# A change to a kernel

A Trainium2 kernel in raw Bass. Each change is traced through the code before it is run; then its result is given, and at the end why.

## The inputs

From the reference program:

~~~python
D_MODEL = 1024
BATCH = 1
SEQ = 256
DEPTH = 1
RWKV_WIDTH = D_MODEL // 2
RWKV_HEAD = 64
RWKV_HEADS = RWKV_WIDTH // RWKV_HEAD
DECAY_RANK = 64
AAA_RANK = 64
GATE_RANK = 128
RWKV_SPLITS = (RWKV_WIDTH, 2 * RWKV_WIDTH, 3 * RWKV_WIDTH,
               3 * RWKV_WIDTH + DECAY_RANK, 3 * RWKV_WIDTH + DECAY_RANK + AAA_RANK)
N_RWKV_COLS = 3 * RWKV_WIDTH + DECAY_RANK + AAA_RANK + GATE_RANK
LNX_EPS = 64e-5
S5_WIDTH = D_MODEL // 2
S5_GROUP = 16
S5_GROUPS = S5_WIDTH // S5_GROUP
S5_STATE = 64
STEP_MIN = 1e-3
STEP_MAX = 1e-1
N_IN_COLS = N_RWKV_COLS + S5_WIDTH + 2 * D_MODEL
D_FF = 256 * ((8 * D_MODEL // 3 + 255) // 256)
CONV_WIDTH = 3
NORM_EPS = 1e-6
DEPTH_2 = 2
CTX_LEN = 256
GRID_W = 64
GLA_HEADS = 4
GLA_KEY = D_MODEL // 2
GLA_VAL = D_MODEL
GLA_DK = GLA_KEY // GLA_HEADS
GLA_DV = GLA_VAL // GLA_HEADS
GLA_GATE_RANK = 16
GLA_TAU = 16.0
GLA_CHUNK = 64
MLA_HEADS = D_MODEL // 128
MLA_Q_RANK = 3 * D_MODEL // 8
MLA_KV_RANK = D_MODEL // 4
MLA_NOPE = 128
def setup_inputs(seed=0):
    out = dict(first_inputs(seed))
    for name, value in second_inputs(seed + 1).items():
        if name != "x":
            out[name + "_2"] = value
    return out
def setup_inputs(seed=0):
    import zlib
    import numpy as np
    out = dict(_drawn_inputs(seed))
    spreads = {}
    factors = {'b_gate': 8.0,
     'rwkv_w2': 8.0,
     'rwkv_lnx_b': 4.528,
     's5_a_re': 8.0,
     's5_b_glu': 8.0,
     'ffn_conv_b': 3.477,
     'ctx_2': 8.0,
     'c_ctx_2': 8.0,
     'b_ada_2': 6.305,
     'b_in_2': 8.0,
     'gla_wa_f_2': 8.0,
     'gla_ba_f_2': 44.443,
     'gla_wa_b_2': 8.0,
     'gla_ba_b_2': 33.67,
     'gla_norm_g_2': 8.0,
     'mla_q_norm_2': 8.0,
     'mla_kv_norm_2': 8.0,
     'mla_wuq_2': 8.0,
     'mla_wukv_2': 6.327,
     'mla_wo_2': 6.447,
     'conv_dw_2': 2.856,
     'conv_db_2': 8.0,
     'conv_ln_g_2': 35.404,
     'conv_ln_b_2': 64.0,
     'ffn_db_2': 8.0}
    for name, (base, spread) in spreads.items():
        noise = np.random.default_rng([zlib.crc32(name.encode()), seed]).standard_normal(out[name].shape)
        drawn = base * np.exp(spread * noise) if base else spread * noise
        out[name] = __import__('jax').numpy.asarray(drawn.astype(out[name].dtype))
    for name, factor in factors.items():
        out[name] = (out[name] * factor).astype(out[name].dtype)
    return out
~~~

## The kernel

This version passes the check below. Parts that the changes do not touch are left out, as marked.

~~~python
from contextlib import ExitStack
import numpy as np
import concourse.bass as bass
from concourse import mybir
P = 128
F32 = mybir.dt.float32
U32 = mybir.dt.uint32
ALU = mybir.AluOpType
ACT = mybir.ActivationFunctionType
AX_X = mybir.AxisListType.X
D = 1024
DT = D // P
TX = 256
# ... lines 14 to 25 left out
FT = FF1 // P
LAYERS = 2
GH, GDK, GDV = 4, 128, 256
# ... lines 29 to 31 left out
ALPHA = (2.0 * LAYERS) ** 0.25
CW = 31
CPAD = (CW - 1) // 2
IN0 = dict(q=0, k=512, v=1024, r=2048, f=3072, b=3088, cq=3104, ckv=3488, kr=3744, ca=3808, cg=4832, gate=5856)
PRS = 3
# ... lines 37 to 43 stand in the diff
ADA_FFN1 = ()
RING = 6
WARM = 12
SLAB = 8
BANKS = 8
ADA = 6 * D // 512
CONDW = 32 + 2 * (ADA - 1)
# ... lines 51 to 66 left out
def shape_tables():
# ... lines 68 to 78 left out
    one = np.concatenate([t[n] for n in ONE_NAMES], 1)
# ... lines 80 to 98 left out
    part = np.zeros((P, P))
    part[[64 * e + s for e in range(2) for s in swapped(64)], np.arange(P)] = 1
    return one, np.concatenate(mats + masks + [rope, twice.astype(np.float32), part.astype(np.float32)], 1)
ONE_NAMES = ["ident", "blk64", "low16 up16", "lowoff id64", "up64 upd64", "strips"]
# ... lines 103 to 106 left out
TWO_TURN = TWO_ROPE + 2 * TX
TWO_COLS = TWO_TURN + 2 * P
# ... lines 109 to 145 left out
PARAMS = param_specs()
# ... lines 147 to 150 left out
        self.tag, self.l, self.up, self.down, self.hn, self.src, self.ready = tag, l, up, down, n // 2, src, ready
        self.z, self.zz, self.u, self.turns, self.down_turns, self.wsum, self.part = z, zz, u, turns, down_turns, wsum, part
# ... lines 153 to 169 left out
        self.hn, self.wsum, self.part, self.seq = hn, wsum, part, seq
    def before(self, key, back=1):
        i = self.seq.index(key) - back
        return self.seq[i] if i >= 0 else None
class Steps:
    def __init__(self, sem, table):
        self.sem, self.table, self.n = sem, table, 0
    def step(self, name=None):
        self.n += 1
        if name is not None:
            self.table[name] = (self.sem, self.n)
        return 1
def build(nc, t_in, out, known):
    table, stream, slab_last, job_of, slab_at = {}, [], {}, {}, {}
    ctx = ExitStack()
    with ctx:
        total = 53200
        sb = ctx.enter_context(nc.sbuf_tensor("sb", [P, total], F32))
        ps = ctx.enter_context(nc.psum_tensor("ps", [P, BANKS, 512], F32))
        sem = lambda n: ctx.enter_context(nc.semaphore(n))
# ... lines 190 to 196 stand in the diff
            return a.rearrange("p a b c -> p (a b c)")
        def flat(a):
            return a.rearrange("p a b -> p (a b)")
        def alloc(*shape):
            n = int(np.prod(shape))
            a = sb[:, top[0]:top[0] + n]
            top[0] += n
            assert top[0] <= total, top[0]
            if len(shape) == 2:
                a = a.rearrange("p (a b) -> p a b", b=shape[1])
            elif len(shape) == 3:
                a = a.rearrange("p (a b c) -> p a b c", b=shape[1], c=shape[2])
            return a
        ring = alloc(RING, SLAB, P)
        par = alloc(len(PARAMS))
        one = alloc(len(ONE_NAMES), P)
        C = {n: one[:, i, :] for i, n in enumerate(ONE_NAMES)}
# ... lines 214 to 216 left out
        mod = alloc(LAYERS, 48, 2)
# ... lines 218 to 220 left out
        coef = alloc(LAYERS * 2, 2 * DT, 2)
        cond = alloc(DT, CONDW)
        base_top = top[0]
        def pc(key, i=0, n=1):
            c = PCOL[(key, i)] if (key, i) in PCOL else PCOL[key + (i,)]
            return par[:, c:c + n]
        pe = act = ve = po = None
        names = dict(loaded, V=vector_steps, A=scalar_steps, G=pool_steps, T=tensor_jobs)
        T, A, V, G = (Steps(x, table) for x in "TAVG")
# ... lines 230 to 233 left out
        def at(step):
            return step_of(step)[1]
# ... lines 236 to 247 left out
        rows1 = alloc(ROWS_1)
# ... lines 249 to 309 left out
        H = alloc(DT, 512)
        b2_mark = top[0]
        two = alloc(TWO_COLS)
# ... lines 313 to 382 left out
        u2 = alloc(FT, 512)
# ... lines 384 to 386 left out
        ffn2 = [Ffn(("f2", l), l, "ffn_wup_2", "ffn_wdown_2", w, H, ("A", ("H", l, 1, DT - 1)), z2_of[l], None, u2,
# ... lines 388 to 394 left out
        after_qk, o_at, rg_at = e_top + GH * 9 * P, e_top + 12288, e_top + 16384
        in_src, in_pairs, out_src, gate_src, out_pairs, conv_src, mix_src, mix_pairs = [], [], [], [], [], [], [], []
        for l, w in enumerate((512, TX)):
# ... lines 398 to 401 left out
            out_src.append(Source(("out", l), w // 2, lambda k: O[:, k, :], O, turns_at(rg_at, w // 2)))
            out_pairs.append(Pairs(w // 2, sums_at(b2_mark + 8960), parts_at(b2_mark + 8960 + 3072, w // 2),
# ... lines 404 to 406 left out
            mix_pairs.append(Pairs(w // 2, sums_at(b2_mark + 8960), parts_at(b2_mark + 8960 + 3072, w // 2),
                                   [("cp", l, m) for m in (2, 4, 6)] + [("wp", l, m) for m in (2, 4, 6)]))
        after_turns = e_top + 7168 + 16 * TX
        glu_pairs = [Pairs(w // 2, [area(a, 3, 4, P) for a in (e_top + 7168 - 4 * P - 3 * 4 * P, e_top - 896)], parts_at(after_turns, w // 2),
                           ([("up2", l, m) for m in range(6)] + [("cqp", l, 0), ("up2", l, 6), ("ckvp", l, 0), ("up2", l, 7)]) if l == 0
# ... lines 412 to 417 stand in the diff
        mo_src = Source(("mo", 0), TX, lambda k: mO[:, k, :], mO, turns_at(mla_at + 4096, TX))
        mo_pairs = Pairs(TX, [area(mla_at + 18432, 3, 4, P), area(mla_at + 8192, 3, 4, P)], parts_at(mla_at + 10240, TX),
# ... lines 420 to 423 left out
        cl_squares = [lnS, lnq[:, 0], lnq[:, 1]] + [sb[:, mla_at + 4096 + i * 512:mla_at + 4608 + i * 512] for i in range(4)] + [gtc[:, DT - 1]]
# ... lines 425 to 430 left out
        def open_job(key, hold=False):
            while jobs[0] % BANKS in held:
                jobs[0] += 1
            b = jobs[0] % BANKS
            jobs[0] += 1
            if hold:
                held.add(b)
            if b in bank_job:
                pe.wait_ge(*step_of(("free", bank_job[b])))
            bank_job[b] = key
            job_of[key] = b
            return ps[:, b, :]
# ... lines 443 to 448 left out
        def slab_done(ins, last):
            if open_slabs and not last:
                s = open_slabs.pop()
                slab_last[s] = ("slab", s)
                ins.then_inc(tensor_jobs, T.step(("slab", s)))
# ... lines 454 to 462 left out
        def tile4(name, l, r0, c):
# ... lines 464 to 468 left out
            first = tile(name, l, r0, c)
# ... lines 470 to 506 left out
        def t_up_blocks(f, m):
            key, hn = f.key(m), f.hn
            src = lambda r, c: lambda k: f.src[:, 4 * r + k, f.cols(c)]
            turn = lambda i: lambda k: f.turns[:, i, k, :]
            a11, a12 = block_row((key, 1), f.up, f.l, 0, 4, m * P)
            b = open_job((key, "b"))[:, 0:hn]
            part_product(b, a11, src(0, 0), True).then_inc(tensor_jobs, T.step(("job", (key, "P1"))))
# ... lines 514 to 519 left out
            part_product(c, sums[0], turn(0), True).then_inc(tensor_jobs, T.step(("job", (key, "P5"))))
            pe.wait_ge(vector_steps, at(("S2", key)))
            pe.wait_ge(scalar_steps, at(("P1", key)))
            part_product(b, sums[1], turn(1), False).then_inc(tensor_jobs, T.step(("job", (key, "P6"))))
            a = open_job((key, "a"))[:, 0:hn]
            part_product(a, a12, src(1, 0), True).then_inc(tensor_jobs, T.step(("job", (key, "a"))))
            pe.wait_ge(vector_steps, at(("S3", key)))
            pe.wait_ge(scalar_steps, at(("P6", key)))
            part_product(b, a21, turn(2), False).then_inc(tensor_jobs, T.step(("job", (key, "P7"))))
            pe.wait_ge(vector_steps, at(("S4", key)))
            pe.wait_ge(scalar_steps, at(("P5", key)))
            part_product(c, sums[2], src(1, 1), False).then_inc(tensor_jobs, T.step(("job", (key, "c"))))
            pe.wait_ge(scalar_steps, at(("P7", key)))
            part_product(b, a22, turn(3), False).then_inc(tensor_jobs, close_job((key, "b")))
# ... lines 534 to 559 left out
        def v_up_parts(f, m):
# ... lines 561 to 570 left out
            ve.tensor_tensor(f.z(e, 0, 1), f.part[:, 2, :], bank((key, "c"))[:, 0:f.hn], ALU.add).then_inc(vector_steps, V.step(("C12", key)))
# ... lines 572 to 580 left out
        def t_pair(g, key, s, name, l, c1, c2, ready=None, first=False, product=part_product):
            hn, x = g.hn, g.seq.index(key) % 2
            src = lambda r, c: lambda k: s.block(r, c, k)
            turn = lambda i: lambda k: s.turns[:, i, k, :]
# ... lines 585 to 588 left out
            product(b, a11, src(0, 0), True).then_inc(tensor_jobs, T.step(("job", (key, "P1"))))
# ... lines 590 to 595 left out
            product(c, sums[0], turn(0), True).then_inc(tensor_jobs, T.step(("job", (key, "P5"))))
            pe.wait_ge(vector_steps, at(("S2", key)))
            pe.wait_ge(scalar_steps, at(("P1", key)))
            product(b, sums[1], turn(1), False).then_inc(tensor_jobs, T.step(("job", (key, "P6"))))
            a = open_job((key, "a"))[:, 0:hn]
            product(a, a12, src(1, 0), True).then_inc(tensor_jobs, T.step(("job", (key, "a"))))
            pe.wait_ge(vector_steps, at(("S3", key)))
            pe.wait_ge(scalar_steps, at(("P6", key)))
            product(b, a21, turn(2), False).then_inc(tensor_jobs, T.step(("job", (key, "P7"))))
            pe.wait_ge(vector_steps, at(("S4", key)))
            pe.wait_ge(scalar_steps, at(("P5", key)))
            product(c, sums[2], src(1, 1), False).then_inc(tensor_jobs, T.step(("job", (key, "c"))))
            pe.wait_ge(scalar_steps, at(("P7", key)))
            product(b, a22, turn(3), False).then_inc(tensor_jobs, close_job((key, "b")))
# ... lines 610 to 624 left out
        def a_pair_part(g, key, i, scale=1.0, bias=None):
# ... lines 626 to 637 left out
        def v_pair_parts(g, key, dst, scale=1.0, view=lambda x: x, then=None):
            for name, m, c, part_, job, bk in (("C11", 0, 0, 0, "a", "a"), ("C22", 1, 1, 1, None, None), ("C12", 0, 1, 2, "c", "c")):
                if job is None:
                    ve.wait_ge(scalar_steps, at(("P7", key)))
                    ve.tensor_tensor(dst(m, c), view(g.part[:, 1, :]), view(g.part[:, 3, :]), ALU.add).then_inc(vector_steps, V.step((name, key)))
                else:
# ... lines 644 to 646 left out
                    if scale == 1.0:
                        ve.tensor_tensor(dst(m, c), view(g.part[:, part_, :]), src, ALU.add).then_inc(vector_steps, V.step((name, key)))
# ... lines 649 to 654 left out
        def t_down_blocks(f, p):
            o, hn = {}, f.hn
            for j, (k0, half) in enumerate(DOWN):
# ... lines 658 to 662 left out
                turn = lambda i: lambda k: f.down_turns[:, i, 4 * j + k, :]
                u = lambda q, c: lambda k: f.u[:, k0 + q * half + k, f.cols(c)]
                by = {"P1": (a11, u(0, 0), None), "P2": (a12, u(1, 0), None), "P6": (sums[1], turn(0), "S2"), "P5": (sums[0], u(0, 1), "S1"),
                      "P3": (sums[2], u(1, 1), "S4"), "P7": (a21, turn(1), "S3"), "P4": (a22, turn(2), None)}
                for n_, bk, x in DOWN_BANKS:
# ... lines 668 to 678 left out
                    elif j == 2 and (x == 1 or n_ in ("P3", "P7")):
                        ins.then_inc(tensor_jobs, T.step(("job", (f.tag, "dn", p, bk))))
# ... lines 681 to 693 left out
                    ve.wait_ge(vector_steps, V.n)
                    ve.tensor_tensor(t[:, 2, i, :], hi[:, x], t[:, 0, i, :], ALU.subtract).then_inc(vector_steps, V.step((f.tag, "down_turns", j)))
# ... lines 696 to 704 stand in the diff
                ve.wait_ge(tensor_jobs, at(("job", key)))
                return bank(key)[:, x * f.hn:(x + 1) * f.hn]
# ... lines 707 to 711 left out
            def block(m, c, a, b, bk):
# ... lines 713 to 715 left out
                if store is not None:
# ... lines 717 to 733 left out
        def project(key, name, l, ms, kt, rhs, n, ready=None):
# ... lines 735 to 743 left out
        def project_halves(jobs_, name, l, ready):
            o = [open_job(key) for key, _ in jobs_]
            w = [[tile(name, l, k * P, c) for _, c in jobs_] for k in range(DT)]
            for c in (1, 0):
                cols = slice(c * TX, (c + 1) * TX)
                for k in range(DT):
                    pe.wait_ge(*step_of(ready(k, c)))
                    for j, (key, _) in enumerate(jobs_):
                        ins = pe.matmul(o[j][:, cols], w[k][j], H[:, k, cols], start=(k == 0), stop=(k == DT - 1), skip_group_check=True)
                        if k == DT - 1 and c == 0:
                            ins.then_inc(tensor_jobs, T.step(("job", key)) if j < len(jobs_) - 1 else close_job(key))
        def project_across(jobs_, name, l, kt, rhs, n, ready):
            o = [open_job(key) for key, _ in jobs_]
            for k in range(kt):
                pe.wait_ge(*step_of(ready(k)))
                for j, (key, ms) in enumerate(jobs_):
# ... lines 760 to 763 left out
                    if k == kt - 1:
                        ins.then_inc(tensor_jobs, T.step(("job", key)) if j < len(jobs_) - 1 else close_job(key))
        def bank(key):
            return ps[:, job_of[key], :]
        def ones_sum(key, src, kt, n, stat="ones"):
# ... lines 769 to 796 left out
        def v_norm(tag, src, dst, gain, resid=None):
# ... lines 798 to 1008 left out
        def t_chain():
            for s, (res, lh, rh, who) in enumerate(CHAIN):
                if s == len(CHAIN) // 2:
                    more_ada()
                for e in range(2):
# ... lines 1014 to 1019 left out
                    for u in range(8):
                        for to in HALVES:
                            by = C["id64"][to, :] if rh is None else mats(e, rh)[to, u, :]
# ... lines 1023 to 1199 left out
        def v_s5a():
# ... lines 1201 to 1270 left out
            for k in range(8):
# ... lines 1272 to 1275 left out
                c0, s0, c1, s1 = rot[:, 0, :, 0:d], rot[:, 1, :, 0:d], rot[:, 0, :, d:2 * d], rot[:, 1, :, d:2 * d]
# ... lines 1277 to 1437 left out
        def a_ffn1():
            act.wait_ge(tensor_jobs, at(("job", ("up", 0))))
            act.wait_ge(vector_steps, at("zf_pads"))
            o = bank(("up", 0)).rearrange("p (a b) -> p a b", b=TX)
            act.copy(zf[0][:, :, 2:TX + 2], o).then_inc(scalar_steps, A.step(("free", ("up", 0))))
# ... lines 1443 to 1513 left out
            table[("cv", m)] = table[("u1", m)]
# ... lines 1515 to 1532 stand in the diff
            pe.wait_ge(scalar_steps, at(("free", ("ada", l))))
            o = open_job(("adt", l))
            for i in range(4):
                ins = pe.matmul(o[:, 2 * ADA * i:2 * ADA * (i + 1)], mrow[:, i * P:(i + 1) * P], C["strips"][:, 0:2 * ADA],
                                start=True, stop=True)
            ins.then_inc(tensor_jobs, close_job(("adt", l)))
        def a_ada(l):
            act.wait_ge(tensor_jobs, at(("job", ("ada_group", l, ADA - 1))))
# ... lines 1541 to 1555 stand in the diff
            cols = slice(c * TX, (c + 1) * TX)
            for k in ks:
                act.activation(H[:, k, cols], X[:, k, cols], ACT.Identity, bias=mod[:, 0, k, c:c + 1],
                               scale=mod[:, 0, DT + k, c:c + 1]).then_inc(scalar_steps, A.step(("Hc", 0, 0, k, c)))
                table[("H", 0, 0, k)] = table[("Hc", 0, 0, k, c)]
        def a_mod(l, part, n, ready):
            act.wait_ge(vector_steps, at(("mod", l)))
            for k in range(DT):
                act.wait_ge(*step_of(ready(k)))
                for c in range(n // TX):
                    act.activation(H[:, k, c * TX:(c + 1) * TX], X[:, k, c * TX:(c + 1) * TX], ACT.Identity,
                                   bias=mod[:, l, 3 * part * DT + k, c:c + 1],
                                   scale=mod[:, l, (3 * part + 1) * DT + k, c:c + 1]).then_inc(scalar_steps, A.step(("H", l, part, k)))
        def hr(n):
            return lambda k: H[:, k, 0:n]
        def t_gla_in(l, n):
# ... lines 1572 to 1588 left out
            for j in range(4):
                t_pair(g, ("vp", l, j), s, "w_in_2", l, IN0["v"] + 2 * j * P, IN0["v"] + (2 * j + 1) * P, product=turned_product)
# ... lines 1591 to 1595 left out
        def a_gla_in(l, n):
            g = in_pairs[l]
            for m in range(2):
                act.wait_ge(tensor_jobs, at(("job", ("k", l, m))))
# ... lines 1600 to 1605 stand in the diff
            act.wait_ge(tensor_jobs, at(("job", (key, "b"))))
            act.activation(kT[:, 3, 0:TX], bank((key, "b"))[:, 0:TX], ACT.Identity, bias=b[1]).then_inc(scalar_steps, A.step(("free", (key, "b"))))
# ... lines 1608 to 1638 left out
        def v_gla_in(l, n):
# ... lines 1640 to 1643 left out
            pair_sums(g, 0)
            if l:
# ... lines 1646 to 1656 stand in the diff
                    ve.tensor_scalar(qT[:, m + 1, 0:TX], bank((key, "b"))[:, 0:TX], pc(("b_in", l, "q"), m + 1), scale,
                                     ALU.add, ALU.mult).then_inc(vector_steps, V.step(("free", (key, "b"))))
# ... lines 1659 to 1664 left out
            if l == 0:
                v_gate2(l, "c")
# ... lines 1667 to 1672 stand in the diff
                ve.wait_ge(vector_steps, V.n)
                cols = slice(2 * j * P, (2 * j + 2) * P)
                ve.tensor_tensor(vt[:, :, cols], vt[:, :, cols], v_bias[:, cols].unsqueeze(1).to_broadcast([P, 4, 2 * P]), ALU.add).then_inc(vector_steps, V.step(("vt", l, j)))
# ... lines 1676 to 1717 left out
            def step(i):
                cols = gate_tmp(ph)[:, i * w:(i + 1) * w]
                if i == 0:
                    both_tables()
                act.wait_ge(scalar_steps, A.n)
                act.activation(cols, cols, ACT.Exp, scale=-1.0).then_inc(scalar_steps, A.step())
                act.wait_ge(scalar_steps, A.n)
                act.activation(cols, cols, ACT.Ln, bias=eps_col[:, 2:3]).then_inc(scalar_steps, A.step(("lsg", l, ph)))
# ... lines 1726 to 1767 left out
                ins.then_inc(tensor_jobs, close_job(("D", l, u, "cs"[w])))
# ... lines 1769 to 1778 left out
                ins.then_inc(tensor_jobs, close_job(("at", l, u, "d")))
# ... lines 1780 to 1795 left out
                    ins.then_inc(tensor_jobs, close_job(("at", l, u, j)))
# ... lines 1797 to 1851 left out
        def t_ctx_D(s):
# ... lines 1853 to 1858 left out
            ins.then_inc(tensor_jobs, close_job(("D", 1, s, "s")))
            o = open_job(("D", 1, s, "t"))
            c0 = P - 32 if d == 0 else 0
            for hd in range(GH):
                ins = pe.matmul(o[:, hd * 32:(hd + 1) * 32], gl[:, d, tt % 2, hd * P:(hd + 1) * P], mrows(d)[:, c0:c0 + 32], start=True, stop=True)
            ins.then_inc(tensor_jobs, close_job(("D", 1, s, "t")))
# ... lines 1865 to 1874 left out
                ins.then_inc(tensor_jobs, close_job(("D", 1, y, "cs"[w])))
# ... lines 1876 to 1880 left out
            ins.then_inc(tensor_jobs, close_job(("at", 1, y, "d")))
# ... lines 1882 to 1897 left out
                ins.then_inc(tensor_jobs, close_job(("at", 1, y, j)))
# ... lines 1899 to 1980 left out
            act.activation(tile_decay[:, s, :], bank(("D", 1, s, "t"))[:, 0:P].rearrange("p (a b) -> p a b", b=32)[:, :, 31 if d == 0 else 0],
                           ACT.Exp, scale=-1.0 / 16).then_inc(scalar_steps, A.step(("free", ("D", 1, s, "t"))))
# ... lines 1983 to 2169 left out
        def p_own_prod(y):
            d, tt = UNITS_1[y][2:4]
            tok = slice(tt * P, (tt + 1) * P)
            if y == 4:
                po.wait_ge(tensor_jobs, at(("job", (("vp", 1, 3), "b"))))
            else:
                po.wait_ge(tensor_jobs, at(("job", ("at", 1, y - 1, 2))))
            for lev in range(LEVELS):
                po.wait_ge(scalar_steps, at(("E", 1, y, lev)))
# ... lines 2179 to 2185 stand in the diff
            if l == 0:
                more_ada(ADA_FILL.get(place, 0))
        def a_fill(l, place):
            for m in R_FILL[l].get(place, ()):
                a_r(l, 512 if l == 0 else TX, m)
        def a_gla_cum(l, u, ph, i, d, tt):
# ... lines 2192 to 2196 left out
            if need_o:
                if u > 0 and needs(l, *list(units(l))[u - 1][0:2])[0]:
# ... lines 2199 to 2268 left out
        def p_gla_prod(l, u, ph, i, d, tt):
            if needs(l, ph, i)[0]:
                tok = slice(tt * P, (tt + 1) * P)
                po.wait_ge(scalar_steps, at(("free", ("k", l, 3))))
                if u > 0 and needs(l, *list(units(l))[u - 1][0:2])[0]:
                    po.wait_ge(tensor_jobs, at(("job", ("at", l, u - 1, 2))))
                for lev in range(LEVELS):
                    po.wait_ge(scalar_steps, at(("E", l, u, lev)))
# ... lines 2277 to 2324 left out
        def v_gla_S(l, u, ph, i, d, tt):
            if needs(l, ph, i)[1]:
# ... lines 2327 to 2333 left out
                nxt = ("c", 1) if (ph, i) == ("c", 0) else (("x", 0) if (ph, i) == ("c", 1) else ("x", 1))
# ... lines 2335 to 2375 left out
            project(("r", l, m), "w_in_2", l, [IN0["r"] + m * P], DT, hr(n), n)
        def a_r(l, n, m):
# ... lines 2378 to 2383 stand in the diff
            for hd in range(GH):
                pe.wait_ge(scalar_steps, at(("osq", l, hd)))
# ... lines 2386 to 2412 left out
        def a_branch_0(l, n):
# ... lines 2414 to 2417 left out
            for key in g.seq:
                kind, _, m = key
# ... lines 2420 to 2443 left out
        def v_branch_0(l, n):
            g, hn = out_pairs[l], n // 2
            for i, key in enumerate(g.seq):
# ... lines 2447 to 2449 left out
                kind, _, m = key
# ... lines 2451 to 2474 left out
        def a_branch(l, n, b, gbuf, first=0):
# ... lines 2476 to 2485 left out
        def a_branch_1(l, n):
            g, hn, late = mo_pairs, n // 2, None
            for key in g.seq:
                kind, _, m = key
# ... lines 2490 to 2507 left out
        def v_branch_1(l, n, done):
            g, hn = mo_pairs, n // 2
            ve.wait_ge(tensor_jobs, at(("job", ("mo", l, MH - 1))))
            for i, key in enumerate(g.seq):
                kind, _, m = key
# ... lines 2513 to 2617 left out
        def t_kr(l):
            o = open_job(("kr", l))
            turn = two[:, TWO_TURN:TWO_TURN + P]
            pe.matmul(o, turn[64:128, :], lr[64:128, :], start=True, stop=True).then_inc(tensor_jobs, close_job(("kr", l)))
        def t_mla_in_first(l, n):
            g, s = glu_pairs[l], gate_src[l]
            for key in g.seq:
                kind, _, m = key
# ... lines 2626 to 2755 left out
        def rope(x, turned, key, name=None):
# ... lines 2757 to 2896 left out
        def a_mla_exp(l, n, hd, qt, k0):
# ... lines 2898 to 2902 left out
            act.activation(pr[s][:, k0:512], bank(("sc", l, hd, qt))[:, k0:512], ACT.Exp, bias=smx[:, s, 1:2], scale=MLA_SCALE,
                                  accum_out=smx[:, s, 2:3]).then_inc(scalar_steps, A.step(("ex", l, hd, qt)))
# ... lines 2905 to 3105 left out
        def t_branch_c_first(l, n):
            for key in cg_pairs.seq:
                kind, _, m = key
# ... lines 3109 to 3268 left out
        def a_ln_close_halves(tag, nxt, ks):
# ... lines 3270 to 3283 left out
            def modulate(k, c):
                act.wait_ge(vector_steps, at((tag, "nrm", k, c)))
                act.activation(H[:, k, half(c)], X[:, k, half(c)], ACT.Identity, bias=a[:, DT + k, c:c + 1],
                               scale=a[:, k, c:c + 1]).then_inc(scalar_steps, A.step(("Hc", *nxt, k, c)))
# ... lines 3288 to 3323 left out
        def a_ln_close(tag, n, nxt, ks=range(DT)):
# ... lines 3325 to 3334 left out
            if nxt is None:
                for k in range(DT):
                    act.wait_ge(vector_steps, at((tag, "nrm", k)))
                    act.activation(X[:, k, 0:n], X[:, k, 0:n], ACT.Identity, bias=pc(("ln2_b", LAYERS - 1), k),
                                   scale=pc(("ln2_g", LAYERS - 1), k)).then_inc(scalar_steps, A.step((tag, "out", k)))
                return
            a = coef[:, 2 * nxt[0] + nxt[1]]
            for k in range(DT):
                act.wait_ge(vector_steps, at((tag, "nrm", k)))
                for c in range(n // TX):
                    cols = slice(c * TX, (c + 1) * TX)
# ... lines 3346 to 3358 stand in the diff
            paired = jobname == "wo2"
# ... lines 3360 to 3370 stand in the diff
                def resid(e, c):
                    ve.wait_ge(vector_steps, V.n)
                    x = X[:, m + e, c * hn:(c + 1) * hn]
                    ve.scalar_tensor_tensor(out=x, in0=gct[:, e, c * hn:(c + 1) * hn], scalar=mod[:, l, gate * DT + m + e, col(c):col(c) + 1],
                                            in1=x, op0=ALU.mult, op1=ALU.add).then_inc(vector_steps, V.step())
                v_pair_parts(g, key, lambda e, c: gct[:, e, c * hn:(c + 1) * hn], then=resid)
                if first_done is not None:
# ... lines 3378 to 3380 left out
                ve.scalar_tensor_tensor(out=x, in0=bank((key, "b"))[:, 0:hn], scalar=mod[:, l, gate * DT + m + 1, 0:1],
# ... lines 3382 to 3398 left out
            def block_resid(m, c):
# ... lines 3400 to 3403 left out
                ve.scalar_tensor_tensor(out=x, in0=f.part[:, 2, :], scalar=gain_, in1=x, op0=ALU.mult, op1=ALU.add).then_inc(vector_steps, V.step())
# ... lines 3405 to 3461 left out
            if n == 512:
                sum_squares(range(1, DT - 2))
                if paired:
                    def first():
# ... lines 3466 to 3519 left out
        def v_late_affine(tag, n, gain, beta, nxt):
            for k in range(DT):
                ve.wait_ge(scalar_steps, at(("H", *nxt, k)))
                v_affine(tag, Xk, n, gain, beta, k)
        def v_affine(tag, buf, n, gain, beta, k):
            ve.wait_ge(vector_steps, at((tag, "nrm", k)))
            ve.tensor_scalar(buf(k)[:, 0:n], buf(k)[:, 0:n], pc(gain, k), pc(beta, k), ALU.mult, ALU.add).then_inc(vector_steps, V.step((tag, "out", k)))
# ... lines 3527 to 3534 stand in the diff
            for m in (2, 4, 6):
                t_pair(mix_pairs[l], ("wp", l, m), mix_src[l], "w_out_2", l, m * P, (m + 1) * P, first=(m == 2))
                if m == PIVOT:
                    t_ln_pivot(("l1", l), n)
        def v_resid(l, n, jobname, gate, m):
            ve.wait_ge(tensor_jobs, at(("job", (jobname, l, m))))
            for c in range(n // TX):
                ve.scalar_tensor_tensor(out=X[:, m, c * TX:(c + 1) * TX], in0=bank((jobname, l, m))[:, c * TX:(c + 1) * TX],
                                                scalar=mod[:, l, gate * DT + m, c:c + 1], in1=X[:, m, c * TX:(c + 1) * TX],
# ... lines 3544 to 3573 left out
        def a_ffn2(l, n):
# ... lines 3575 to 3589 left out
            else:
                for m in range(FT):
                    a_up2(l, n, m)
                    if l == 0 and m == ADA_OUT_2:
                        a_ada(1)
# ... lines 3595 to 3600 stand in the diff
                act.wait_ge(vector_steps, at(("u2", l, m - 2)))
            for g in range(2):
# ... lines 3603 to 3610 left out
        def a_center2(l, n, m):
            e, c = m % 2, n // TX
            if m >= 2:
                act.wait_ge(vector_steps, at(("u2", l, m - 2)))
            act.wait_ge(vector_steps, at(("C12", ffn2[l].key(m))))
            act.wait_ge(scalar_steps, at(("free", (ffn2[l].key(m), "b"))))
# ... lines 3617 to 3619 left out
        def a_silu2(l, n, m):
            act.wait_ge(vector_steps, at(("cz", l, m)))
            act.activation(zb2[m % 2][:, 0, 0:n], zb2[m % 2][:, 0, 0:n], ACT.Silu).then_inc(scalar_steps, A.step(("si", l, m)))
# ... lines 3623 to 3661 left out
        def v_conv2(l, n, m):
# ... lines 3663 to 3670 left out
            table[(("f2", l), "cz", m)] = table[("cz", l, m)]
        def v_mul2(l, n, m):
            ve.wait_ge(scalar_steps, at(("si", l, m)))
# ... lines 3674 to 3680 stand in the diff
            nonlocal pe
            pe = tensor
# ... lines 3683 to 3741 left out
        def _(scalar):
# ... lines 3743 to 3746 left out
            act.wait_ge(loaded["par"], at("loaded_par"))
# ... lines 3748 to 3796 left out
        def _(vector):
# ... lines 3798 to 3804 left out
            ve.wait_ge(loaded["par"], at("loaded_par"))
            ve.wait_ge(loaded["x0"], at("loaded_x0"))
            ve.wait_ge(loaded["x1"], at("loaded_x1"))
# ... lines 3808 to 3863 left out
        def _(gpsimd):
            nonlocal po
            po = gpsimd
            po.wait_ge(loaded["par"], at("loaded_par"))
            po.dma_start(flat(cond), t_in["cond"]).then_inc(loaded["cond"], 16)
            po.dma_start(flat_of(s5b), t_in["s5b"]).then_inc(loaded["s5"], 16)
            po.dma_start(flat_of(s5c), t_in["s5c"]).then_inc(loaded["s5"], 16)
            po.wait_ge(vector_steps, at(("free", ("ys", 3))))
            po.dma_start(rows1, t_in["rows1"]).then_inc(loaded["rows1"], 16)
            po.wait_ge(vector_steps, at("rwkv_done"))
            po.dma_start(X[:, :, TX:512], t_in["ctx"]).then_inc(loaded["ctx"], 16)
            po.wait_ge(vector_steps, at(("b2_free", 0)))
            for l in range(LAYERS):
                if l:
                    po.wait_ge(vector_steps, at(("b2_free", l)))
                po.dma_start(rowsl, t_in["rowsl"][l]).then_inc(loaded["rowsl%d" % l], 16)
# ... lines 3880 to 3891 stand in the diff
                sp.dma_start(xT[:, 4 * e:4 * e + 4, :], t_in["x"][:, 4 * e:4 * e + 4, :]).then_inc(loaded["x%d" % e], 16)
            sp.dma_start(par, t_in["par"]).then_inc(loaded["par"], 16)
            n_slabs = (len(stream) + SLAB - 1) // SLAB
            for s in range(n_slabs):
                if s >= RING:
                    sp.wait_ge(tensor_jobs, at(slab_last[s - RING]))
                sp.dma_start(ring[:, s % RING, :, :], t_in["w"][s]).then_inc(slab_loaded[s % RING], 16)
                if s == 2:
                    sp.dma_start(one, t_in["one"]).then_inc(loaded["one"], 16)
            for a, b in ((0, 4), (4, 6), (6, DT)):
                sp.wait_ge(scalar_steps, at((("l2", LAYERS - 1), "out", b - 1)))
# ... lines 3903 to 3905 left out
def _layout(inputs, stream):
# ... lines 3907 to 3911 left out
    cond = np.zeros((P, DT, CONDW), f)
    cond[:, :, 2 * ADA - 2:2 * ADA] = np.stack([a["c_2"][0], a["c_ctx_2"]], 1).reshape(DT, P, 2).transpose(1, 0, 2)
    m["cond"] = cond.reshape(P, CONDW * DT)
    one, two = shape_tables()
    m["one"], m["two"] = one.reshape(P, len(ONE_NAMES), P), two
    par = np.zeros((P, len(PARAMS)), f)
    flat = {}
    for i, (key, name, l, ch) in enumerate(PARAMS):
# ... lines 3920 to 3923 left out
        par[keep, i] = v[[ch[p] for p in keep]]
# ... lines 3925 to 3927 left out
    rows1 = np.zeros((P, ROWS_1), f)
# ... lines 3929 to 3932 left out
    for n in ("b", "c"):
        t = np.zeros((2, S5_TILES, P, 32), f)
        for r, part in enumerate(("re", "im")):
            w = a[f"s5_{n}_{part}"][0]
            if n == "c":
                w = w.transpose(0, 2, 1)
            w = w.reshape(S5_TILES, 2, 64, 16)
            for e in range(2):
                t[r, :, e * 64:(e + 1) * 64, e * 16:(e + 1) * 16] = w[:, e]
        m["s5" + n] = np.ascontiguousarray(t.transpose(2, 0, 1, 3)).reshape(P, -1)
    rowsl = np.zeros((LAYERS, P, 512), f)
    rowsl[:, 0:16] = a["gla_wa_f_2"]
    rowsl[:, 32:48] = a["gla_wa_b_2"]
    rowsl[:, 16] = a["gla_ba_f_2"]
# ... lines 3947 to 3952 stand in the diff
        if t is None:
            continue
# ... lines 3955 to 3959 left out
            dst[:, keep] = src[r0:r0 + P, [SPECIAL[c][p] for p in keep]]
        else:
# ... lines 3962 to 3968 stand in the diff
    shapes = dict(_SHAPES, w=(n_slabs, P, SLAB, P))
    t_in = {n: nc.dram_tensor(f"in_{n}", s, F32, kind="ExternalInput").ap() for n, s in shapes.items()}
    out = nc.dram_tensor("out_xt", (P, DT, TX), F32, kind="ExternalOutput").ap()
    stream, table = build(nc, t_in, out, known)
    return nc, stream, table
def kernel(**inputs):
# ... lines 3975 to 3977 left out
    _, stream, table = make(new, {}, 1024)
    nc, stream, _ = make(new, table, len(stream) // SLAB)
# ... lines 3980 to 3983 left out
~~~

## The check

Each version is built for the chip and then run in the instruction-level simulator with its race detector on. The run must end, and the outputs must be finite and agree with the reference within bounds. A version can fail by a data race, a semaphore race, a deadlock, NaN or inf, wrong values, a read of memory that it has not written, or a refusal by the build. The simulator fills memory that was never written with NaN and refuses most reads of bytes that still belong to an earlier tile. The race detector takes semaphore waits and drains, with what follows from them, as order. Queue order serves between TensorE's matmuls and transposes, except in the row-tile case below; on another engine it does not order a compute instruction's write after an earlier compute instruction's read, whatever the distance. It also counts as data races, when nothing orders them, two engines on one PSUM bank and 32-partition quadrant, reads included; two matmuls from different row tiles of one tiling mode into one bank and quadrant; and two Pool instructions in which different Q7 cores both read or both write the same 16 partitions, the cores being counted from each operand's start partition. A wait on an engine's compute instruction covers its earlier compute instructions. Most reads of SBUF or PSUM bytes last written under another tensor's name are refused, padding included.

## Change 1, to the kernel above

~~~diff
--- before.py
+++ after.py
@@ -37,7 +37,11 @@
 GATES_AHEAD = 3
 ADA_OUT = 17
 ADA_OUT_2 = 2
-ADA_HEADS = (2, 5)
+ADA_HEADS = (3,)
+ADA_COLUMNS = list(range(16, 32)) + list(range(16))
+ADA_EARLY = 16
+ADA_BY_PE = [list(range(6 * D // 512)), list(range(8, 6 * D // 512))]
+ROW_BUFS = (3, 4)
 BLOCKED = ('f1', 'l0', 'l1')
 DOWN = [(0, 4), (8, 4), (16, 3)]
 DOWN_BANKS = [("P1", "A", 0), ("P2", "A", 1), ("P6", "B", 0), ("P5", "B", 1), ("P3", "C", 0), ("P7", "D", 0), ("P4", "E", 0)]
@@ -190,7 +194,8 @@
         vector_steps, scalar_steps, pool_steps = sem("vector_steps"), sem("scalar_steps"), sem("pool_steps")
         tensor_jobs = sem("tensor_jobs")
         slab_loaded = [sem(f"slab_loaded{i}") for i in range(RING)]
-        loaded = {n: sem("loaded_" + n) for n in ("x0", "x1", "par", "one", "rows1", "s5", "two0", "two1", "rowsl0", "rowsl1", "cond", "ctx")}
+        loaded = {n: sem("loaded_" + n) for n in ("x0", "x1", "par", "one", "rows1", "s5", "two0", "two1", "rowsl0", "rowsl1", "cond", "ctx", "crow0", "crow1")}
+        column_loaded = [sem(f"column_loaded{i}") for i in range(4)]
         out_stored = sem("out_stored")
         top = [0]
         def flat_of(a):
@@ -412,6 +417,11 @@
                            else [("cqp", l, 0)] + [("up2", l, m) for m in range(2, DT)])
                      for l, w in enumerate((512, TX))]
         gate_pair = [area(e_top + 2048 + i * 1024, 1, 2, 512)[:, 0] for i in range(2)]
+        flat_area = lambda at_, *shape: sb[:, at_:at_ + int(np.prod(shape))].rearrange("p (a b) -> p a b", b=shape[1])
+        ffn_at = b2_mark + FT * 512
+        cond_rows = [flat_area(rg_at, 1, D), flat_area(ffn_at, 2, D)]
+        column_bufs = [flat_area(rg_at + D, 3, D), flat_area(base_top, 4, D)]
+        product_out = sb[:, ffn_at + 2 * D:ffn_at + 3 * D]
         mla_at = b2_mark + 8960
         head_gates = [gtm, gtmp]
         head_src = Source(("gate1", 0), TX, lambda k: H[:, k, :], H, turns_at(mla_at, TX))
@@ -696,9 +706,17 @@
         def v_down_parts(f, p, dst, store=None, first_done=None):
             if p == 0:
                 down_sums(f, 1)
+            by_columns = f.tag == ("f2", 0)
+            if by_columns and p in (1, 2):
+                v_columns(2)
             for q in (3 * p + 2, 3 * p + 3):
                 if q < 12:
                     down_sums(f, q)
+                if by_columns and q == 3 * p + 2:
+                    v_columns(3)
+            if by_columns and p == 3:
+                v_columns_bias(0, 16, 2)
+                f.columns_done()
             got = {n_: ((f.tag, "dn", p, bk), x) for n_, bk, x in DOWN_BANKS}
             def ps_of(n_):
                 key, x = got[n_]
@@ -1515,18 +1533,20 @@
         def t_ada(l, j):
             if (l, j) == (0, 0):
                 pe.wait_ge(scalar_steps, at("cond"))
-            o = open_job(("ada", l), hold=True) if j == 0 else ps[:, job_of[("ada", l)], :]
+            first = j == ADA_BY_PE[l][0]
+            o = open_job(("ada", l), hold=True) if first else ps[:, job_of[("ada", l)], :]
             c0 = 2 * (ADA - 1 - j)
             for k in range(DT):
                 w = tile4("w_ada_2", l, k * P, j * 512)
                 q = 32 * (k % 4)
-                ins = pe.matmul(o[q:q + 32, :], cond[:, k, c0:c0 + 32], w, start=(j == 0 and k < 4), stop=(j == ADA - 1 and k >= 4),
+                ins = pe.matmul(o[q:q + 32, :], cond[:, k, c0:c0 + 32], w, start=(first and k < 4), stop=(j == ADA - 1 and k >= 4),
                                 skip_group_check=True)
             ins.then_inc(tensor_jobs, close_job(("ada_group", l, j)))
         ada_done = [0]
         def more_ada(n=1):
             for _ in range(n):
-                t_ada(ada_done[0] // ADA, ada_done[0] % ADA)
+                l, j = [(l, j) for l in range(LAYERS) for j in ADA_BY_PE[l]][ada_done[0]]
+                t_ada(l, j)
                 ada_done[0] += 1
         def t_ada_tr(l):
             held.discard(job_of[("ada", l)])
@@ -1541,15 +1561,58 @@
             act.copy(mrow, bank(("ada", l))).then_inc(scalar_steps, A.step(("free", ("ada", l))))
         def v_ada_tr(l):
             ve.wait_ge(tensor_jobs, at(("job", ("adt", l))))
+            j0 = ADA_BY_PE[l][0]
             for i in range(4):
-                m_ = mod[:, l].rearrange("p (j i) c -> p j i c", i=4)[:, :, i, :]
-                b = pc(("b_ada", l), 0, 48).rearrange("p (j i) -> p j i", i=4)[:, :, i:i + 1].to_broadcast([P, ADA, 2])
-                ve.tensor_tensor(m_, bank(("adt", l))[:, 2 * ADA * i:2 * ADA * (i + 1)].rearrange("p (j c) -> p j c", c=2), b,
+                m_ = mod[:, l].rearrange("p (j i) c -> p j i c", i=4)[:, j0:, i, :]
+                b = pc(("b_ada", l), 0, 48).rearrange("p (j i) -> p j i", i=4)[:, j0:, i:i + 1].to_broadcast([P, ADA - j0, 2])
+                ve.tensor_tensor(m_, bank(("adt", l))[:, 2 * ADA * i:2 * ADA * (i + 1)].rearrange("p (j c) -> p j c", c=2)[:, j0:], b,
                                  ALU.add).then_inc(vector_steps, V.step(("free", ("adt", l))))
             ve.wait_ge(vector_steps, V.n)
-            for part in range(2):
+            for part in range(l, 2):
                 a0 = (3 * part + 1) * DT
                 ve.tensor_scalar(mod[:, l, a0:a0 + DT, :], mod[:, l, a0:a0 + DT, :], 1.0, None, ALU.add).then_inc(vector_steps, V.step(("mod", l)))
+        def column_buf(i):
+            e = int(i >= ADA_EARLY)
+            q = i - e * ADA_EARLY
+            b = q % ROW_BUFS[e]
+            return e, b, q // ROW_BUFS[e] + (len(range(b, ADA_EARLY, ROW_BUFS[0])) if e and b < ROW_BUFS[0] else 0)
+        def p_columns(e):
+            first = e * ADA_EARLY
+            for i in range(first, ADA_EARLY if e == 0 else len(ADA_COLUMNS)):
+                _, b, _ = column_buf(i)
+                if i - first >= ROW_BUFS[e]:
+                    po.wait_ge(vector_steps, at(("column", i - ROW_BUFS[e])))
+                po.dma_start(column_bufs[e][:, b, :], t_in["wa"][i]).then_inc(column_loaded[b], 16)
+        def p_cond_rows(e):
+            for c in range(1 + e):
+                po.dma_start(cond_rows[e][:, c, :], t_in["crow"][c]).then_inc(loaded["crow%d" % e], 16)
+        def a_cond_rows(e):
+            act.wait_ge(loaded["crow%d" % e], at("loaded_crow%d" % e))
+            for c in range(1 + e):
+                act.activation(cond_rows[e][:, c, :], cond_rows[e][:, c, :], ACT.Silu).then_inc(scalar_steps, A.step(("crow", e)))
+        column_next = [0]
+        def v_columns(n):
+            for i in range(column_next[0], column_next[0] + n):
+                e, b, turn = column_buf(i)
+                a, w = ADA_COLUMNS[i], column_bufs[e][:, b, :]
+                ve.wait_ge(scalar_steps, at(("crow", e)))
+                ve.wait_ge(column_loaded[b], 16 * (turn + 1))
+                if e:
+                    if i > ADA_EARLY:
+                        ve.wait_ge(vector_steps, at(("product", i - 1)))
+                    ve.scalar_tensor_tensor(out=product_out, in0=w, scalar=1.0, in1=cond_rows[e][:, 1, :], op0=ALU.mult, op1=ALU.mult,
+                                            accum_out=mod[:, 1, a, 1:2]).then_inc(vector_steps, V.step(("product", i)))
+                    ve.wait_ge(vector_steps, at(("product", i)))
+                ve.scalar_tensor_tensor(out=w, in0=w, scalar=1.0, in1=cond_rows[e][:, 0, :], op0=ALU.mult, op1=ALU.mult,
+                                        accum_out=mod[:, 1, a, 0:1]).then_inc(vector_steps, V.step(("column", i)))
+            column_next[0] += n
+        def v_columns_bias(a0, a1, c):
+            ve.wait_ge(vector_steps, V.n)
+            ve.tensor_tensor(mod[:, 1, a0:a1, 0:c], mod[:, 1, a0:a1, 0:c], pc(("b_ada", 1), a0, a1 - a0).unsqueeze(2).to_broadcast([P, a1 - a0, c]),
+                             ALU.add).then_inc(vector_steps, V.step())
+            if a0 == 0:
+                ve.wait_ge(vector_steps, V.n)
+                ve.tensor_scalar(mod[:, 1, DT:2 * DT, :], mod[:, 1, DT:2 * DT, :], 1.0, None, ALU.add).then_inc(vector_steps, V.step())
         def a_mod_half(c, ks):
             act.wait_ge(vector_steps, at(("mod", 0)))
             act.wait_ge(loaded["ctx"], at("loaded_ctx"))
@@ -1600,6 +1663,8 @@
                 if m == 0:
                     act.wait_ge(vector_steps, at(("b2_free", l)))
                 act.activation(kT[:, m, :], bank(("k", l, m)), ACT.Identity, bias=pc(("b_in", l, "k"), m)).then_inc(scalar_steps, A.step(("free", ("k", l, m))))
+            if l == 0:
+                a_cond_rows(0)
             key, b = ("kp", l, 2), [pc(("b_in", l, "k"), m) for m in (2, 3)]
             for i, bias in enumerate((b[0], None, b[0], b[1])):
                 a_pair_part(g, key, i, bias=bias)
@@ -1646,11 +1711,14 @@
                 v_late_affine(("l2", l - 1), TX, ("ln2_g", l - 1), ("ln2_b", l - 1), (l, 0))
             pair_sums(g, 1)
             v_pair_parts(g, ("kp", l, 2), lambda m, c: kT[:, 2 + m, c * TX:(c + 1) * TX])
+            if l == 0:
+                v_columns(3)
             i = 1
             for m in range(0, 4, 2):
                 if n == 512:
                     i += 1
                     pair_sums(g, i)
+                    v_columns(3)
                     key = ("qp", l, m)
                     v_pair_parts(g, key, lambda e, c: qT[:, m + e, c * TX:(c + 1) * TX], scale=scale)
                     ve.wait_ge(tensor_jobs, at(("job", (key, "b"))))
@@ -1667,6 +1735,10 @@
             ve.wait_ge(*step_of("loaded_rowsl%d" % l))
             for j in range(4):
                 pair_sums(g, i + 1 + j)
+                if l == 0:
+                    v_columns((1, 2, 2, 2)[j])
+                    if j == 3:
+                        v_columns_bias(16, 32, 1)
                 key = ("vp", l, j)
                 v_pair_parts(g, key, lambda m, c: vt[:, 2 * c:2 * c + 2, (2 * j + m) * P:(2 * j + m + 1) * P], view=token_pairs)
                 ve.wait_ge(scalar_steps, at(("free", (key, "b"))))
@@ -2179,7 +2251,7 @@
                 po.tensor_tensor(halves(QK[:, :, lev, :], lev, d), halves(kT[:, :, tok], lev, d), halves(E[:, :, lev, :], lev, d),
                                  ALU.mult).then_inc(pool_steps, G.step(("Kp", 1, y, lev)))
         R_FILL = [{"start": (0,), 0: (1,), 1: (2,), 2: (3,), 3: (4,), 4: (5,), 5: (6,), 6: (7,)}, {"start": (0,), 0: (1,), 2: (2, 3), 4: (4,), 5: (5,), 6: (6,), 7: (7,)}]
-        ADA_FILL = {"start": 2, 1: 1, 2: 1, 3: 1, 4: 1, 5: 1, 6: 1}
+        ADA_FILL = {"start": 2}
         def t_fill(l, place):
             for m in R_FILL[l].get(place, ()):
                 t_r(l, 512 if l == 0 else TX, m)
@@ -2378,6 +2450,8 @@
             act.wait_ge(tensor_jobs, at(("job", ("r", l, m))))
             if m == 4:
                 act.wait_ge(vector_steps, at(("gl", l, "x")))
+            if (l, m) == (0, 0):
+                act.wait_ge(vector_steps, at(("column", ADA_EARLY - 1)))
             act.activation(rg[:, m, 0:n], bank(("r", l, m))[:, 0:n], ACT.Silu, bias=pc(("b_in", l, "r"), m)).then_inc(scalar_steps, A.step(("free", ("r", l, m))))
         def t_gla_out(l, n):
             t_gate(l, n, 0, 0 if l else 1)
@@ -3346,13 +3420,15 @@
                     act.activation(H[:, k, cols], X[:, k, cols], ACT.Identity, bias=a[:, DT + k, c:c + 1],
                                    scale=a[:, k, c:c + 1]).then_inc(scalar_steps, A.step(("H", *nxt, k)))
         def v_coef(l, part, gain, beta):
+            w = 1 if (l, part) == (1, 1) else 2
             a = coef[:, 2 * l + part]
-            up = mod[:, l, (3 * part + 1) * DT:(3 * part + 2) * DT, :]
-            by = lambda key: pc(key, 0, DT).unsqueeze(2).to_broadcast([P, DT, 2])
-            ve.tensor_tensor(a[:, 0:DT, :], up, by(gain), ALU.mult).then_inc(vector_steps, V.step())
-            ve.tensor_tensor(a[:, DT:2 * DT, :], up, by(beta), ALU.mult).then_inc(vector_steps, V.step())
-            ve.wait_ge(vector_steps, V.n)
-            ve.tensor_tensor(a[:, DT:2 * DT, :], a[:, DT:2 * DT, :], mod[:, l, 3 * part * DT:(3 * part + 1) * DT, :], ALU.add).then_inc(vector_steps, V.step(("coef", l, part)))
+            up = mod[:, l, (3 * part + 1) * DT:(3 * part + 2) * DT, 0:w]
+            by = lambda key: pc(key, 0, DT).unsqueeze(2).to_broadcast([P, DT, w])
+            ve.wait_ge(vector_steps, V.n)
+            ve.tensor_tensor(a[:, 0:DT, 0:w], up, by(gain), ALU.mult).then_inc(vector_steps, V.step())
+            ve.tensor_tensor(a[:, DT:2 * DT, 0:w], up, by(beta), ALU.mult).then_inc(vector_steps, V.step())
+            ve.wait_ge(vector_steps, V.n)
+            ve.tensor_tensor(a[:, DT:2 * DT, 0:w], a[:, DT:2 * DT, 0:w], mod[:, l, 3 * part * DT:(3 * part + 1) * DT, 0:w], ALU.add).then_inc(vector_steps, V.step(("coef", l, part)))
         def part_of(gate):
             return gate // 3
         def v_ln_close(l, n, jobname, gate, tag, gain, beta, nxt):
@@ -3360,11 +3436,15 @@
             if paired:
                 g, hn = mix_pairs[l], n // 2
                 v_turns(mix_src[l])
-            if nxt is not None:
+            def next_coef():
                 v_coef(*nxt, gain, beta)
                 ve.wait_ge(vector_steps, V.n)
                 for key in (gain, beta):
                     ve.tensor_scalar(pc(key, 0, DT), pc(key, 0, DT), ALPHA, None, ALU.mult).then_inc(vector_steps, V.step())
+            if nxt == (1, 0):
+                ffn2[0].columns_done = next_coef
+            elif nxt is not None:
+                next_coef()
             def out_pair(m, first_done=None):
                 key = ("wp", l, m)
                 col = lambda c: c if n == 512 else 0
@@ -3527,8 +3607,6 @@
         def Xk(k):
             return X[:, k, :]
         def t_wout(l, n):
-            if l == 0:
-                more_ada()
             for m in range(2):
                 project(("wo2", l, m), "w_out_2", l, [m * P], DT, lambda k: Y[:, k, 0:n], n,
                         ready=(lambda k: ("Y", l, 2, k)) if m == 0 else None)
@@ -3595,6 +3673,8 @@
                     if m >= 1:
                         a_silu2(l, n, m - 1)
             a_silu2(l, n, FT - 1)
+            if l == 0:
+                a_cond_rows(1)
         def a_up2(l, n, m):
             e, c = m % 2, n // TX
             if m >= 2:
@@ -3674,7 +3754,7 @@
             ve.wait_ge(vector_steps, V.n)
             ve.tensor_tensor(u2[:, m, 0:n], zb2[m % 2][:, 0, 0:n], zb2[m % 2][:, 1, 0:n], ALU.mult).then_inc(vector_steps, V.step(("u2", l, m)))
         for n_, s_ in loaded.items():
-            known_val = {"s5": 32, "rowsl0": 32, "rowsl1": 32, "cond": 16}.get(n_, 16)
+            known_val = {"s5": 32, "rowsl0": 32, "rowsl1": 32, "cond": 16, "crow1": 32}.get(n_, 16)
             table["loaded_" + n_] = (n_, known_val)
         @block.tensor
         def _(tensor):
@@ -3880,12 +3960,18 @@
                 po.dma_start(v_bias, t_in["v_bias"][l]).then_inc(loaded["rowsl%d" % l], 16)
                 po.dma_start(two, t_in["two"]).then_inc(loaded["two%d" % l], 16)
                 if l == 0:
+                    p_cond_rows(0)
+                    p_columns(0)
                     for u, unit_ in enumerate(units(l)):
                         p_gla_prod(l, u, *unit_)
                 else:
                     for y in range(4, 8):
                         p_own_prod(y)
                 p_pads(l)
+                if l == 0:
+                    po.wait_ge(vector_steps, at(("u2", 0, FT - 1)))
+                    p_cond_rows(1)
+                    p_columns(1)
         @block.sync
         def _(sp):
             for e in range(2):
@@ -3947,6 +4033,8 @@
     rowsl[:, 48] = a["gla_ba_b_2"]
     m["rowsl"] = rowsl
     m["v_bias"] = np.ascontiguousarray(np.broadcast_to(a["b_in_2"][:, None, IN0["v"]:IN0["v"] + 1024], (LAYERS, P, 1024)))
+    m["crow"] = np.ascontiguousarray(np.broadcast_to(np.stack([a["c_2"][0], a["c_ctx_2"]])[:, None, :], (2, P, D)))
+    m["wa"] = np.ascontiguousarray(a["w_ada_2"][1].T.reshape(-1, P, D)[ADA_COLUMNS])
     n_slabs = len(stream) // SLAB
     w = np.zeros((n_slabs, P, SLAB, P), f)
     for i, t in enumerate(stream):
@@ -3962,7 +4050,7 @@
             dst[:] = src[r0:r0 + P, c:c + P]
     m["w"] = w
     return m
-_SHAPES = dict(x=(P, DT, TX), ctx=(P, DT, TX), cond=(P, CONDW * DT), one=(P, len(ONE_NAMES), P), two=(P, TWO_COLS), par=(P, len(PARAMS)),
+_SHAPES = dict(wa=(len(ADA_COLUMNS), P, D), crow=(2, P, D), x=(P, DT, TX), ctx=(P, DT, TX), cond=(P, CONDW * DT), one=(P, len(ONE_NAMES), P), two=(P, TWO_COLS), par=(P, len(PARAMS)),
                rows1=(P, ROWS_1), s5b=(P, 2 * S5_TILES * 32), s5c=(P, 2 * S5_TILES * 32), rowsl=(LAYERS, P, 512), v_bias=(LAYERS, P, 1024))
 def make(new, known, n_slabs):
     nc = new()
~~~

### Trace

1. Hunks in order.
- Constants: `ADA_HEADS` drops to one entry; `ADA_COLUMNS`, `ADA_EARLY = 16`, `ADA_BY_PE` and `ROW_BUFS` are new.
- Semaphores `crow0`, `crow1` and four `column_loaded`.
- SBUF views `cond_rows`, `column_bufs` and `product_out`, laid over existing space.
- `v_down_parts` gains column work for tag `("f2", 0)`.
- `t_ada`, `more_ada` and `v_ada_tr` handle only groups 8..11 of layer 1.
- New helpers `p_columns`, `a_cond_rows`, `v_columns` and `v_columns_bias`.
- Calls to them in `a_gla_in`, `v_gla_in`, `a_ffn2` and the Pool block.
- `ADA_FILL` is cut, one `more_ada` is removed from `t_wout`, and `a_r` gains a wait.
- `v_coef` gets a width; for nxt (1, 0) the coefficients move into `columns_done`.
- Host arrays `wa` and `crow`.

2. Do the matmul groups still add up? `ADA_BY_PE` has 12 + 4 = 16 entries, against 24 before. Removed calls: six in `ADA_FILL`, one in `t_wout`, one in `ADA_HEADS` if each entry is one call. That is eight, and 24 - 8 = 16. The place of the heads' calls is not printed; the total agrees.

3. Layer 1 in `t_ada`: `first` is j == 8, so the bank is opened and held there. For j = 8 `c0 = 6`, so the data columns 22 and 23 of `cond` land on rows 16 and 17. k = 0..3 start four quadrants, writing all 512 columns; later groups add. Rows for j < 8 receive zeros, so `act.copy(mrow, ...)` reads written PSUM. `start` also needs `k < 4`, so k = 4..7 accumulate. `v_ada_tr(1)` writes modulation columns 32..47 and adds 1 to 32..39 only, through `range(l, 2)`. No overlap with the Vector columns 0..31.

4. Number of Vector columns. In `v_gla_in` at layer 0: 3, then 3 for each of m = 0 and 2, giving 9; then 1 + 2 + 2 + 2 gives 16. These are modulation columns 16..31. In the down parts: p = 0 gives 3 (q = 2); p = 1 and p = 2 give 2 + 3 each; p = 3 gives 3 (q = 11). Sum 16, for columns 0..15. The bias follows after the last in both places. If layer 1 ran with n == 512, `ADA_COLUMNS[32]` would fail, but the widths `(512, TX)` enumerated over l make layer 1's n equal to TX.

5. Semaphore values. For e = 0, slots 0, 1, 2 take 6, 5 and 5 loads. For i = 16, slot 0 has turn 0 + 6, so the wait is 112, after 96. For i = 19, slot 3 has turn 0 and waits 16. For i = 20, slot 0 has turn 7 and waits 128. For i = 31, b = 3, turn 3, wait 64. Each slot has one DMA in flight: the refill waits on `("column", i - ROW_BUFS[e])`, and that Vector step follows the wait on the earlier load. `crow1` takes two DMAs and is awaited at its full total, 32, which leaves no intermediate value to be met early. A semaphore race does not arise.

6. Hazards within `v_columns`. In the late phase the product reads w, then column i waits for product i and overwrites w in place; the next product waits for product i - 1 before rewriting `product_out`. For i = 16, the first write of `product_out` follows `("crow", 1)`, which follows the DMA, which Pool issues after `("u2", 0, FT - 1)`. Earlier Vector reads there are thus ordered by waits, not by queue order. Both tensor inputs begin at partition 0 in SBUF, a same-quadrant case.

7. Is the accumulated sum consumed safely? `v_columns_bias` starts with `ve.wait_ge(vector_steps, V.n)`; its +1 on columns 8..15 has another; `v_coef` now has its own at the top. The Trainium skill says a following Vector instruction can read a just-written statistic stale without a semaphore, and these waits answer that. Whether the sum operand of `scalar_tensor_tensor` adds the products is a builder matter that the printed lines do not settle.

8. Values. `wa[i]` is a [128, 1024] block of the transposed `w_ada_2[1]`, output a * 128 + p on partition p, matching `mod[p, 1, a]`. `crow` holds c and c_ctx, and both are passed through Silu. Columns 16..31 get only c = 0. Are their c = 1 entries read? `v_coef(1, 1)` uses w = 1; `resid` uses `col(c)`, 0 for n = 256; `v_resid` runs n // TX = 1. The next modulation for (1, 0) needs both columns, and columns 0..15 have both.

9. Moved coefficients. `columns_done` is set in `v_ln_close` before its body proceeds, and runs at p == 3, after columns, bias and +1. The scaling of `pc(gain)` and `pc(beta)` by ALPHA moves with it; the residual sums use `mod` and X, not these gains. Normalisation steps come later on Vector.

10. Deadlock in the early phase? Pool waits `b2_free` for layer 0, then loads; columns 3.. wait for Vector. Vector waits for `("crow", 0)`, which Scalar sets after two k activations, needing PE jobs and the same `b2_free`. No Pool product is needed before. `a_r(0, 0)` waits for column 15, executed at j = 3 before that pair's parts. This would hang only if Scalar reached `a_r(0, 0)` before the vp work for earlier j. Its place "start" is a fill place of the unit stage; the call itself is left out.

11. Deadlock in the late phase? Scalar does `a_silu2` for FT - 1, then waits for crow1; Pool waits for that m's `u2`, which needs only the silu. Vector then waits for Scalar. Pool's refills need columns up to 27, all on Vector before `b2_free` of layer 1. No cycle.

12. Early overlay: `rg_at` to `rg_at + 4096` is eight rows of 512, the extent of `rg`. The new wait in `a_r(0, 0)` orders all later rows on Scalar behind the last column, and covers `cond_rows[0]` too. One more tenant shows: `a_r` waits for `("gl", l, "x")` at m == 4, so gate temporaries for "x" may lie over rows 4..7, under slots 1 and 2. If Scalar fills those before `a_r(0, 0)`, a race follows. The definition of `gate_tmp` and the call order are left out, as are the areas of `in_src` and `in_pairs`. This cannot be closed.

13. Late overlay: `ffn_at` is b2_mark + 22 * 512, past an area of `u2`'s size; `column_bufs[1]` takes 4096 floats at `base_top`. H is also 4096 floats, so it is a plausible tenant, with its up readers finished by `("u2", 0, FT - 1)` and its next `modulate` waiting for Vector `nrm` after the columns. The allocations between are left out, so neither tenancy is proved.

14. Forecast. Counts, semaphore totals, data layout and column widths agree. The riskiest new access is the column DMA into the `rg` area; `act.wait_ge(vector_steps, at(("column", ADA_EARLY - 1)))` closes it against `rg`'s own writes, while the gate temporaries stay open. No printed line yields a fault, so a pass is expected, with a data race on an overlay as the main alternative.

Verdict before the run: it passes the check (chance of passing: 69 in 100).

### Result

The version passed the check. It also gave the right result on a Trainium2 chip.

## Why change 1 passed

A near version deadlocked:

~~~text
DeadlockException: Deadlock detected!
simulate(): machine quiescent with 52 timeline(s) still parked — deadlock:
  core 0 I-14950: parked on SemWait { wait: SyncWait { sync_type: semaphore, id: 100, ant_name: Some("vector_steps"), wait_mode: sem_ge_imm, wait_value: Some(2458), wait_reg: None }, receive_overhead_ns: 8 }
  core 0 I-21183: parked on SemWait { wait: SyncWait { sync_type: semaphore, id: 127, ant_name: Some("column_loaded3"), wait_mode: sem_ge_imm, wait_value: Some(96), wait_reg: None }, receive_overhead_ns: 11 }
[cut]
~~~

From that version to this one:

~~~diff
--- before.py
+++ after.py
@@ -1576,5 +1576,5 @@
             q = i - e * ADA_EARLY
             b = q % ROW_BUFS[e]
-            return e, b, q // ROW_BUFS[e] + (len(range(b, ADA_EARLY, ROW_BUFS[0])) if e else 0)
+            return e, b, q // ROW_BUFS[e] + (len(range(b, ADA_EARLY, ROW_BUFS[0])) if e and b < ROW_BUFS[0] else 0)
         def p_columns(e):
             first = e * ADA_EARLY
~~~

The change shares four `column_loaded` semaphores between two phases with different slot counts, `ROW_BUFS = (3, 4)`. A Vector wait in the second phase must therefore add the loads that slot already took in the first.

Sixteen early columns over three slots give slots 0, 1 and 2 six, five and five loads. Slot 3 gets none. `if e and b < ROW_BUFS[0] else 0` encodes this: column 19, the first on slot 3, waits for 16 and column 31 for 64, exactly its four loads (19, 23, 27, 31).

The near version tested only `if e`. For b = 3, `len(range(3, 16, 3))` counts 3, 6, 9, 12 and 15, so five loads that never happened. Column 19 then waits for 16 * (5 + 1) = 96, the value in the message: `column_loaded3`, `wait_value: Some(96)`. All four loads would reach only 64. The refill also waits for `("column", 19)`, so the count stays at 16. The parked `vector_steps` wait for 2458 is likely downstream of that; the message does not name its pair.

The deciding rule comes from the code: a wait value must be reachable by the increments that can be issued before that wait passes.

The trace in hindsight. The forecast was right. Step 5 decided it: it recounts the slots as 6, 5 and 5, starts slot 3 at turn 0 and gets 16 for column 19 and 64 for column 31, the values the near version missed.



Steps 12 and 13 rested on left-out lines (the gate temporaries over `rg`, the tenants at `base_top` and `ffn_at`), and step 10 on an unprinted call place. The passing run settles for the checker that no race or deadlock arises there. Step 7's open point, the sum operand of `scalar_tensor_tensor`, is settled too: it builds, and the right result came out on a Trainium2 chip.

To carry over. When one semaphore per buffer slot is kept across two phases with different slot counts, count the increments of each slot separately, above all for a slot that exists only in the later phase, and compare its first wait with the loads that can have been issued by then.
